# A change to a kernel

A Trainium2 kernel in raw Bass. Each change is traced through the code before it is run; then its result is given, and at the end why.

## The inputs

From the reference program:

~~~python
D_MODEL = 1024
BATCH = 1
SEQ = 256
DEPTH = 2
SSM_GROUP = 16
SSM_GROUPS = 32
SSM_WIDTH = SSM_GROUP * SSM_GROUPS
SSM_STATE = 64
N_HEADS = 8
HEAD_DIM = 64
V_DIM = 2 * HEAD_DIM
QK_WIDTH = N_HEADS * 2 * HEAD_DIM
ATTN_WIDTH = N_HEADS * V_DIM
Q_BLOCK = 128
ROPE_THETA = 10000.0
IN_COLS = SSM_WIDTH + 2 * QK_WIDTH + ATTN_WIDTH + 2 * D_MODEL
SPLITS = [SSM_WIDTH,
          SSM_WIDTH + QK_WIDTH,
          SSM_WIDTH + 2 * QK_WIDTH,
          SSM_WIDTH + 2 * QK_WIDTH + ATTN_WIDTH,
          SSM_WIDTH + 2 * QK_WIDTH + ATTN_WIDTH + D_MODEL]
D_FF = 2816
N_EXPERTS = 8
TOP_K = 2
N_DENSE = (DEPTH + 1) // 2
N_MOE = DEPTH // 2
EPS = 1e-6
SUBLN_EPS = 1e-5
kernel_name = 'hybrid_s5_diffattn_moe_trunk'
~~~

The reference program's inputs, by name, type and shape:

~~~text
x: float32 [1, 256, 1024]
positions: int32 [1, 256]
mix_norm: float32 [2, 1024]
w_in: float32 [2, 1024, 5632]
ssm_lambda_re: float32 [2, 32, 64]
ssm_lambda_im: float32 [2, 32, 64]
ssm_log_dt: float32 [2, 32]
ssm_b_re: float32 [2, 32, 64, 16]
ssm_b_im: float32 [2, 32, 64, 16]
ssm_c_re: float32 [2, 32, 16, 64]
ssm_c_im: float32 [2, 32, 16, 64]
ssm_d: float32 [2, 32, 16]
w_glu: float32 [2, 512, 512]
b_glu: float32 [2, 512]
lambda_q1: float32 [2, 64]
lambda_k1: float32 [2, 64]
lambda_q2: float32 [2, 64]
lambda_k2: float32 [2, 64]
subln: float32 [2, 128]
w_proj_ssm: float32 [2, 512, 1024]
w_proj_attn: float32 [2, 1024, 1024]
w_out: float32 [2, 1024, 1024]
ffn_norm: float32 [2, 1024]
dense_w_gate: float32 [1, 1024, 2816]
dense_w_up: float32 [1, 1024, 2816]
dense_w_down: float32 [1, 2816, 1024]
router_w: float32 [1, 1024, 8]
moe_w_gate: float32 [1, 8, 1024, 2816]
moe_w_up: float32 [1, 8, 1024, 2816]
moe_w_down: float32 [1, 8, 2816, 1024]
final_norm: float32 [1024]
~~~

## The kernel

This version passes the check below. Parts that the changes do not touch are left out, as marked.

~~~python
import math
from contextlib import ExitStack
import numpy as np
import concourse.bass as bass
from concourse import mybir
F32 = mybir.dt.float32
F32R = mybir.dt.float32r
BF16 = mybir.dt.bfloat16
I32 = mybir.dt.int32
U32 = mybir.dt.uint32
ALU = mybir.AluOpType
ACT = mybir.ActivationFunctionType
AX_X = mybir.AxisListType.X
P = 128
SEQ, D, DEPTH = 256, 1024, 2
NT = SEQ // P
KD = D // P
# ... lines 18 to 22 left out
BLK = SEQ // LAGS
# ... lines 24 to 73 left out
NB = 6
# ... lines 75 to 124 left out
TR = []
for _l in range(DEPTH):
    TR += [(_l, "h1", g) for g in range(4)]
    for _s in range(SEG):
        for _w, _h in mixer_mid(_l, _s) + mixer_tail(_l, _s):
            if _w in ("wT", "o", "oT", "bT", "tT"):
                TR.append((_l, _w, _h))
            if _w in ("qkT", "mT"):
                TR += [(_l, _w, 2 * _h), (_l, _w, 2 * _h + 1)]
# ... lines 134 to 143 stand in the diff
    ctx = ExitStack()
    with ctx:
        here = [(nc.sbuf_base + 63) // 64 * 64]
        def at(name, shape, dt, addr):
            return nc.alloc_sbuf_tensor_at(name, list(shape), dt, offset=addr)
# ... lines 149 to 161 left out
        def sem(name):
            return ctx.enter_context(nc.semaphore(name))
        x = sb("x_tok", [P, NT, D])
        a_hT = room(16384)
        hTh = at("hT_hi", [P, KD, SEQ], F32R, a_hT)
        hTl = at("hT_lo", [P, KD, SEQ], F32R, a_hT + 8192)
# ... lines 168 to 171 left out
        identb = sb("identb", [P, P], BF16)
# ... lines 173 to 212 left out
        a_q, a_k, a_v = room(8192), room(8192), room(8192)
# ... lines 214 to 216 left out
        a_att = room(6144)
# ... lines 218 to 222 left out
        grow = at("gain_row", [P, D], F32, a_q + 4096)
        xn = at("x_normed", [P, NT, D], F32, a_v)
# ... lines 225 to 240 left out
        SS = at("s5_states", [P, 2, 2, 4 * BLK], F32, a_rr + 8192)
# ... lines 242 to 245 left out
        Bl = [at(f"s5_b_powers{l}", [P, 2, PAIRS, LAGS, GCH], F32, (a_q, a_k)[l]) for l in range(DEPTH)]
# ... lines 247 to 249 left out
        ropeA = at("rope_a", [P, 512], F32, a_att)
        ropeB = at("rope_b", [P, 512], F32, a_att + 2048)
        ropeC = at("rope_c", [P, 512], F32, a_att + 4096)
        prob = at("prob", [P, 2, 384], F32, a_att)
        wT = at("attn_wT", [P, 384], F32, a_att + 3072)
        osq = sb("o_square_out", [P, 256])
        osb = at("o_tok", [P, 256], F32, a_att + 4608)
        Braw = at("s5_b_raw", [P, 2, PAIRS, GCH], F32, a_att + 2048)
        act_t = at("act_ff", [P, 2 * SEQ], F32, a_q)
        sg = at("silu_g", [P, 2 * SEQ], F32, a_q + 2048)
        aTh = at("actT_hi", [P, 2, 2, SEQ], F32R, a_u)
        aTl = at("actT_lo", [P, 2, 2, SEQ], F32R, a_yh)
        hsh = at("hsT_hi", [P, KD, P], F32R, a_k)
        hsl = at("hsT_lo", [P, KD, P], F32R, a_k + 4096)
        moe_act = at("eact_tok", [P, 512], F32, a_q)
        moe_sg = at("esilu_g", [P, 512], F32, a_q + 2048)
        bTh = at("eactT_hi", [P, 2, 4, P], F32R, a_hT)
        bTl = at("eactT_lo", [P, 2, 4, P], F32R, a_hT + 4096)
        rawx = at("w_raw_more", [P, 1, SLOT], F32, a_tab + 8192)
        whx = [at("w_hi_more0", [P, 1, SLOT], F32R, a_rr), at("w_hi_more1", [P, 1, SLOT], F32R, a_tab + 16384)]
# ... lines 270 to 276 stand in the diff
        mp = [a_tab]
        def rt(name, shape, dt=F32):
            a = mp[0]
# ... lines 280 to 285 left out
        lg = rt("logits", [P, NT, 8])
# ... lines 287 to 315 left out
        iota128 = rt("iota128", [P, P])
        iotai = rt("iota_int", [P, P], I32)
        pcol = rt("place_now", [P, NT])
# ... lines 319 to 343 left out
        PS = ctx.enter_context(nc.psum_tensor("psum", [P, 8, 512], F32))
        def bank(b):
            return PS[:, b, :]
        s_raw = [sem(f"raw_landed{p}") for p in range(NR)]
        s_hi, s_lo, s_used = sem("w_hi_ready"), sem("w_lo_ready"), sem("w_used")
        s_x0, s_set, s_cols, s_c, s_b = sem("x_landed"), sem("rows_landed"), sem("columns_landed"), sem("c_landed"), sem("b_landed")
        s_lam = sem("lambda_rows_landed")
        s_gf, s_rw, s_out = sem("final_gain_landed"), sem("router_landed"), sem("out_stored")
        s_pool, s_dve, s_actc = sem("pool_step"), sem("dve_step"), sem("act_step")
        s_const = sem("constants_ready")
        s_q1, s_lams, s_lame = sem("decay_angle_ready"), sem("lambda_sums_ready"), sem("lambda_exp_ready")
        s_ang, s_trig, s_dt = sem("angles_ready"), sem("trig_ready"), sem("dt_ready")
        s_bl, s_e, s_tmz, s_tm = sem("b_powers_ready"), sem("c_powers_ready"), sem("direct_zeroed"), sem("direct_landed")
        s_u4, s_zt = sem("u_lags_landed"), sem("z_landed")
        s_ss, s_rstd, s_xn = sem("norm_sum"), sem("norm_rstd_ready"), sem("x_normed_ready")
        s_gr, s_xf, s_ft = sem("gain_row_landed"), sem("x_summed"), sem("dense_down_written")
        s_tr, s_thi = sem("tr_written"), sem("tr_hi_taken")
        s_trf = [sem("tr_free_even"), sem("tr_free_odd")]
        s_acc, s_accA, s_accV = sem("acc_written"), sem("acc_taken_act"), sem("acc_taken_dve")
        s_rope = sem("roped")
        s_bu, s_buf, s_rot = sem("bu_written"), sem("bu_taken"), sem("turned_back")
        s_yc, s_yv = sem("y_products"), sem("y_taken")
        s_gsq, s_gin, s_gth, s_yg, s_ygh, s_ygl = (sem("gelu_square"), sem("gelu_inner"), sem("gelu_tanh_ready"),
                                                   sem("gelu_ready"), sem("yS_hi_ready"), sem("yS_lo_ready"))
        s_sc, s_nb, s_ex, s_w = sem("scores_written"), sem("exp_bias_ready"), sem("exp_ready"), sem("attn_w_ready")
        s_osq, s_ors, s_on = sem("o_squared"), sem("o_rstd_ready"), sem("o_normed")
        s_m = sem("m_ready")
        s_alo = sem("actT_lo_ready")
        s_gu, s_sg, s_act = sem("gate_up_written"), sem("silu_ready"), sem("act_ready")
        s_lg, s_route = sem("exp_second_ready"), sem("routed")
        s_M = sem("choices_ready")
# ... lines 375 to 380 stand in the diff
        GU0 = NJ
        USED0, USED_ROUND = 2 * USED_MIX + USED_FFN, SEG - NB
# ... lines 383 to 386 left out
        def used(seg, i, r=None):
# ... lines 388 to 402 left out
            if i in LAST_UP:
                return s_gu, r * NB + (GU0 + LAST_UP.index(i) + 1)
# ... lines 405 to 414 left out
        def freed(n, r=None):
            if r is None:
                return s_trf[n % 2], n // 2 + 1
            return s_trf[n % 2], r * (R_TR // 2) + (n // 2 + 1)
# ... lines 419 to 433 left out
        def act_split(act, seg, i, r=None, ahead=False):
# ... lines 435 to 451 left out
            nc.scalar.activation(split_of(seg, i)[0], raw_of(seg, i), ACT.Copy).then_inc(s_hi, 1)
        def dve_split(dve, seg, i, r=None, ahead=False):
            dve.wait_ge(s_hi, nslot(seg, i + (SEG + 1 if ahead else 1), r))
            h, l_ = split_of(seg, i)
            nc.vector.tensor_tensor(l_, raw_of(seg, i), h.bitcast(F32), ALU.subtract).then_inc(s_lo, 1)
# ... lines 457 to 469 left out
            def do(self, ins):
                ins.then_inc(self.s, 1)
                self.n += 1
            def settle(self):
                if self.r is None:
                    self.eng.wait_ge(self.s, self.n)
                else:
                    self.eng.wait_ge(self.s, self.r * self.per + self.n)
        block = ctx.enter_context(nc.Block())
        @block.sync
        def _(sp):
# ... lines 481 to 492 left out
            def load_gain(n):
                sp.dma_start(grow[:, :], t["gain_rows"][n:n + 1, :].to_broadcast([P, D])).then_inc(s_gr, 16)
# ... lines 495 to 513 left out
            def shift_direct(l):
                sp.wait_ge(s_tmz, l + 1)
                sp.wait_ge(*freed(TR_AT[l, "tT", 0]))
# ... lines 517 to 520 left out
            for seg in range(3):
                for i in range(SEG):
# ... lines 523 to 528 left out
                    if (seg, i) == (1, 5):
                        sp.wait_ge(s_xn, 8)
# ... lines 531 to 588 left out
        def _(pool):
# ... lines 590 to 599 left out
            nc.gpsimd.tensor_copy(identb[:, :], ident[:, :]).then_inc(s_const, 1)
            def norm_power(n):
                for q in range(NT):
                    pool.wait_ge(s_ss, NT * n + q + 1)
                    own.do(nc.gpsimd.tensor_scalar(mean[:, q:q + 1], stat[:, q:q + 1], 1.0 / D, EPS, ALU.mult, ALU.add))
# ... lines 605 to 607 left out
            for l in range(DEPTH):
                if l == 1:
                    pool.wait_ge(s_xn, 8)
# ... lines 611 to 625 left out
            own.do(nc.gpsimd.tensor_copy(iota128[:, :], iotai[:, :]))
            own.do(nc.gpsimd.tensor_copy(iota8[:, :], iotai[:, 0:8]))
            own.do(nc.gpsimd.affine_select(out=belowf[:, :], in_=belowf[:, :], compare_op=ALU.is_gt, fill=0.0,
                                           base=0, pattern=[[1, P]], channel_multiplier=-1))
            own.settle()
# ... lines 631 to 644 stand in the diff
                    if ready:
                        act.wait_ge(*ready(q))
                    nc.scalar.activation(outsq[2 * q if final else q][:, :], x[:, q, :], ACT.Square, accum_out=stat[:, q:q + 1]).then_inc(s_ss, 1)
# ... lines 648 to 651 left out
            def norm_hi(l, which):
                for g in range(4):
                    n = TR_AT[l, ("h1", "h2")[which], g]
                    q, kh = g // 2, g % 2
                    act.wait_ge(s_tr, n + 1)
                    nc.scalar.activation(hTh[:, 4 * kh:4 * kh + 4, q * P:(q + 1) * P],
                                         bank(4 + n % 2).rearrange("p (k n) -> p k n", n=P), ACT.Copy).then_inc(s_thi, 1)
# ... lines 659 to 667 left out
            def setup_taken(l, w, h):
                n = TR_AT[l, w, h]
                act.wait_ge(s_tr, n + 1)
                b = bank(4 + n % 2)
                if w == "bT":
                    i = nc.scalar.activation(Bt[:, h // 2, 8 * (h % 2):8 * (h % 2) + 8, :].rearrange("p q n -> p (q n)"), b, ACT.Copy)
                else:
                    i = nc.scalar.activation(TS[:, :, :].rearrange("p q n -> p (q n)"), b[:, 0:PAIRS * GCH], ACT.Copy)
                i.then_inc(s_trf[n % 2], 1)
            act_split(act, 0, 0)
            for l in range(DEPTH):
# ... lines 679 to 686 left out
                for s in range(SEG):
                    if s == 2:
                        if l:
                            act.wait_ge(s_zt, 16 * 32)
                        for q in range(2):
                            act.wait_ge(s_acc, 2 * B0 + q + 1)
                            nc.scalar.activation(uS[:, :, 2 * q:2 * q + 2, :].rearrange("p i c k -> p i (c k)"),
                                                 bank(q).rearrange("p (n i) -> p i n", i=LAGS), ACT.Copy).then_inc(s_accA, 1)
# ... lines 695 to 701 left out
                    if s in (12, 14):
                        b = 5 + (s - 12) // 2
                        for q in range(NT):
                            act.wait_ge(s_acc, 2 * (B0 + b) + q + 1)
                            nc.scalar.activation(v[:, q, (b - 5) * 512:(b - 4) * 512],
                                                 bank(2 * PAIR_OF[b] + q), ACT.Copy).then_inc(s_accA, 1)
# ... lines 708 to 716 left out
                    if 0 <= s - 18 < HEADS:
                        h = s - 18
                        n = TR_AT[l, "oT", h]
                        act.wait_ge(s_tr, n + 1)
                        if h == 0:
                            act.wait_ge(s_yc, QUADS * (l + 1))
                        nc.scalar.activation(yBh[:, h, :], bank(4 + n % 2)[:, 0:256], ACT.Copy,
                                             scale=subg[:, l:l + 1]).then_inc(s_thi, 1)
                    if 0 <= s - 17 < HEADS:
                        act.wait_ge(*freed(TR_AT[l, "o", s - 17]))
# ... lines 727 to 744 left out
                    if s == Z_LANDED_AT:
                        act.wait_ge(s_zt, 16 * 32 * (l + 1))
                        nc.scalar.activation(by_block(ySh), by_lag(zT), ACT.Copy, scale=0.5).then_inc(s_ygh, 1)
                    if s in (6, 8, 10, 12):
                        b = (s - 4) // 2
                        dst = qT if b < 3 else kT
                        for q in range(NT):
                            n = TR_AT[l, "qkT", 2 * b + q]
                            act.wait_ge(s_tr, n + 1)
                            h0 = ((b - 1) % 2) * 4
                            nc.scalar.activation(dst[:, h0:h0 + 4, q * P:(q + 1) * P],
                                                 bank(4 + n % 2).rearrange("p (h n) -> p h n", h=4), ACT.Copy).then_inc(s_trf[n % 2], 1)
                    if 0 <= s - 15 < HEADS:
                        h = s - 15
                        act.wait_ge(s_nb, HEADS * l + h + 1)
                        if h:
                            act.wait_ge(s_tr, TR_AT[l, "wT", h - 1] + 1)
# ... lines 762 to 769 left out
                    if s == 22:
                        act.wait_ge(s_yg, l + 1)
                        nc.scalar.activation(by_block(ySh), by_lag(zT), ACT.Copy, scale=0.25).then_inc(s_ygh, 1)
                    if s in (28, 30):
                        for g in (s - 28, s - 27):
                            n = TR_AT[l, "mT", g]
                            act.wait_ge(s_tr, n + 1)
                            nc.scalar.activation(hTh[:, 2 * g:2 * g + 2, :],
                                                 bank(4 + n % 2).rearrange("p (k n) -> p k n", k=2), ACT.Copy,
                                                 scale=0.5).then_inc(s_thi, 1)
                norm_sums(lambda q: (s_accV, ACCV_L * (l + 1) - NT + NT * q))
                if l == 1:
                    act.dma_start(rw[:, :, :], t["router_w"].rearrange("(c p) e -> p c e", p=P)).then_inc(s_rw, 16)
                    act.wait_ge(s_ss, 4 * NT)
                    act.dma_start(gfin[:, :], t["final_norm"].rearrange("(o d) -> o d", o=1).to_broadcast([P, D])).then_inc(s_gf, 16)
                norm_hi(l, 1)
                if l == 0:
                    split_ahead(act_split, act, seg, SEG - 1)
                    for j in range(NJ):
# ... lines 789 to 799 left out
                        nc.scalar.activation(aTh[:, j % 2], act_t[:, :].rearrange("p (k n) -> p k n", k=2),
                                             ACT.Copy).then_inc(s_thi, 1)
# ... lines 802 to 804 left out
                    norm_sums(lambda q: (s_xf, q + 1))
            act.wait_ge(s_rw, 16)
            nc.scalar.activation(rwh[:, :, :], rw[:, :, :], ACT.Copy).then_inc(s_rwh, 1)
# ... lines 808 to 820 stand in the diff
                def written(name):
                    n = TR0 + ROUND_TR.index(name)
                    act.wait_ge(s_tr, r * R_TR + (n + 1))
                    return bank(4 + n % 2)
                def act_hi(j):
                    b, n = written(f"act{j}"), block_width(j)
# ... lines 827 to 842 stand in the diff
                        act.wait_ge(s_gu, r * NB + (GU0 + j + 1))
                        act.wait_ge(s_act, r * NB + (GU0 + j))
                        nc.scalar.activation(moe_sg[:, 0:n], bank(2 + 4 * (j % 2))[:, 0:n], ACT.Silu).then_inc(s_sg, 1)
                act.wait_ge(s_used, r * USED_ROUND + (USED0 + USED_ROUND))
                for c in range(2):
                    nc.scalar.activation(ysh[:, c * 512:(c + 1) * 512], bank(c), ACT.Copy).then_inc(s_ysh, 1)
            norm_sums(lambda q: (s_xf, NT + q + 1), final=True)
        @block.vector
        def _(dve):
            own = Own(dve, s_dve)
            V = nc.vector
            def norm(n, q, halves=range(2)):
                dve.wait_ge(s_rstd, NT * n + q + 1)
                if q == 0:
                    dve.wait_ge(s_gr, 16 * (n + 1))
                for kh in halves:
                    cs = slice(kh * 512, (kh + 1) * 512)
                    V.scalar_tensor_tensor(xn[:, q, cs], x[:, q, cs], rstd[:, q:q + 1], grow[:, cs],
                                           ALU.mult, ALU.mult).then_inc(s_xn, 1)
# ... lines 862 to 960 left out
            def b_powers(l, part):
# ... lines 962 to 968 left out
                if part == 0:
# ... lines 970 to 972 left out
                    V.tensor_tensor(Bl[l][:, 0], x1, x2, ALU.subtract).then_inc(s_bl, 1)
# ... lines 974 to 1009 left out
            thi = [0]
            def lo_of(dst, src, hi, scale, n, last=True):
                i = V.scalar_tensor_tensor(dst, src, scale, hi.bitcast(F32), ALU.mult, ALU.subtract)
                if last:
                    i.then_inc(s_trf[n % 2], 1)
            def norm_lo(l, which, g):
                n = TR_AT[l, ("h1", "h2")[which], g]
                q, kh = g // 2, g % 2
                dve.wait_ge(s_thi, thi[0] + g + 1)
                at_ = (slice(None), slice(4 * kh, 4 * kh + 4), slice(q * P, (q + 1) * P))
                V.tensor_tensor(hTl[at_], bank(4 + n % 2).rearrange("p (k n) -> p k n", n=P), hTh[at_].bitcast(F32),
                                ALU.subtract).then_inc(s_trf[n % 2], 1)
# ... lines 1022 to 1029 left out
            def rope(l, b, q):
                blk = BLOCK_COUNT * l + b
                dve.wait_ge(s_acc, 2 * blk + q + 1)
                if b > 1 and q == 0:
                    dve.wait_ge(s_tr, TR_AT[l, "qkT", 2 * (b - 1) + 1] + 1)
# ... lines 1035 to 1098 left out
            for l in range(DEPTH):
# ... lines 1100 to 1108 left out
                for s in range(SEG):
                    kt = GELU_AT.get(s)
                    yb = bank(7)[:, (kt % 2) * 256:(kt % 2 + 1) * 256] if kt is not None else None
                    if 0 <= s - 17 < HEADS:
                        h = s - 17
                        n = TR_AT[l, "o", h]
                        dve.wait_ge(s_tr, n + 1)
                        if h:
                            dve.wait_ge(s_tr, TR_AT[l, "oT", h - 1] + 1)
                        V.tensor_copy(osb[:, :], bank(4 + n % 2)[:, 0:256]).then_inc(s_trf[n % 2], 1)
# ... lines 1119 to 1135 left out
                    if 0 <= s - 18 < HEADS:
# ... lines 1137 to 1139 left out
                        dve.wait_ge(s_thi, thi[0])
# ... lines 1141 to 1143 left out
                    if 0 <= s - 16 < HEADS:
                        h = s - 16
                        n = TR_AT[l, "wT", h]
                        dve.wait_ge(s_tr, n + 1)
                        if h:
                            dve.wait_ge(s_tr, TR_AT[l, "o", h - 1] + 1)
                        V.tensor_copy(wT[:, :], bank(4 + n % 2)[:, 0:384]).then_inc(s_trf[n % 2], 1)
# ... lines 1151 to 1168 left out
                    if s == Z_LANDED_AT:
                        dve.wait_ge(s_ygh, 2 * l + 1)
                        V.scalar_tensor_tensor(by_block(ySl), by_lag(zT), 0.5, by_block(ySh).bitcast(F32),
                                               ALU.mult, ALU.subtract).then_inc(s_ygl, 1)
# ... lines 1173 to 1193 left out
                    if s == 23:
                        dve.wait_ge(s_ygh, 2 * (l + 1))
                        V.scalar_tensor_tensor(by_block(ySl), by_lag(zT), 0.25, by_block(ySh).bitcast(F32), ALU.mult,
                                               ALU.subtract).then_inc(s_ygl, 1)
                    if s in (28, 30):
                        for g in (s - 28, s - 27):
                            n = TR_AT[l, "mT", g]
                            thi[0] += 1
                            dve.wait_ge(s_thi, thi[0])
# ... lines 1203 to 1222 left out
                if l == 0:
                    split_ahead(dve_split, dve, seg, SEG - 1)
                    for j in range(NJ):
# ... lines 1226 to 1243 left out
                        thi[0] += 1
                        dve.wait_ge(s_thi, thi[0])
                        V.tensor_tensor(aTl[:, j % 2].rearrange("p k n -> p (k n)"), act_t[:, :],
                                        aTh[:, j % 2].rearrange("p k n -> p (k n)").bitcast(F32),
                                        ALU.subtract).then_inc(s_alo, 1)
# ... lines 1249 to 1257 left out
                            dense_sum(q, c)
                    norm(2, 0)
                    norm_tail(1, 0)
# ... lines 1261 to 1268 stand in the diff
                        i.then_inc(s_S, 1)
                    else:
                        own.do(i)
            n = TR_AT[1, "logitsT", 0]
            dve.wait_ge(s_tr, n + 1)
            V.tensor_copy(lgT[0:EXPERTS, :], bank(4 + n % 2)[0:EXPERTS, 0:SEQ]).then_inc(s_trf[n % 2], 1)
            n = TR_AT[1, "logits", 0]
            dve.wait_ge(s_tr, n + 1)
            V.tensor_copy(lg[:, :, :], bank(4 + n % 2)[:, 0:16].rearrange("p (t e) -> p t e", t=NT)).then_inc(s_trf[n % 2], 1)
            dve.wait_ge(*freed(n))
# ... lines 1279 to 1285 left out
            V.tensor_tensor(ex2[:, :], top[:, :, 1], top[:, :, 0], ALU.subtract).then_inc(s_lg, 1)
            own.settle()
            dve.wait_ge(s_const, 2)
            for q in range(NT):
                own.do(V.tensor_scalar(oh1[:, q, :], iota8[:, :], topf[:, q, 0:1], None, ALU.is_equal))
                own.do(V.tensor_scalar(oh2[:, q, :], iota8[:, :], topf[:, q, 1:2], None, ALU.is_equal))
# ... lines 1292 to 1306 left out
            n = TR_AT[1, "places", 0]
            dve.wait_ge(s_tr, n + 1)
            own.do(V.scalar_tensor_tensor(placed[:, :, :].rearrange("p t e -> p (t e)"), bank(4 + n % 2)[:, 0:16], 1.0,
                                          M[:, :, :].rearrange("p t e -> p (t e)"), ALU.add, ALU.mult))
# ... lines 1311 to 1317 stand in the diff
            own.settle()
            own.do(V.tensor_scalar(rF[:, :], overc[:, 7:8], float(EXPERTS), None, ALU.add))
            for k in range(3):
                own.do(V.tensor_scalar(ohr[:, k, :], overc[:, :], float(k + 1), None, ALU.is_equal))
# ... lines 1322 to 1330 left out
            for k in range(3):
                one = ohr[:, k, :].rearrange("p (o e) -> p o e", o=1).to_broadcast([P, 1 + 2 * NT, 8])
# ... lines 1333 to 1344 left out
            own.do(V.tensor_copy(eI[:, :], eF[:, :]))
            own.settle()
# ... lines 1347 to 1361 stand in the diff
            own.do(V.memset(ST[:, :].bitcast(F32), 0.0))
            own.do(V.memset(ysh[:, :].bitcast(F32), 0.0))
            own.settle()
            V.memset(ysl[:, :].bitcast(F32), 0.0).then_inc(s_ysl, 2)
            def scattered(r, last=False):
                for k, (q, c, b) in enumerate(SCATTERS):
                    if last and k == 2:
                        V.tensor_copy(pcol[:, 0:1], rF[:, :]).then_inc(s_xf, 1)
# ... lines 1370 to 1374 left out
            THI0 = thi[0]
            with dve.Fori(0, rounds) as r:
                own.r = r
                his = [0]
# ... lines 1379 to 1385 stand in the diff
                    V.tensor_tensor(bTl[:, j % 2, 0:n // P].rearrange("p k n -> p (k n)"), bank(4 + t % 2)[:, 0:n],
                                    bTh[:, j % 2, 0:n // P].rearrange("p k n -> p (k n)").bitcast(F32),
                                    ALU.subtract).then_inc(s_trf[t % 2], 1)
                for i in range(SEG):
                    if i == 3:
                        scattered(r)
                        for q in range(NT):
# ... lines 1393 to 1398 stand in the diff
                        own.do(V.tensor_copy(gcol[:, :], gateR[:, :, bass.ds(r, 1)].rearrange("p t o -> p (t o)")))
                    if i in (7, 13, 19, 25):
                        act_lo((i - 7) // 6)
# ... lines 1402 to 1414 stand in the diff
                        dve.wait_ge(s_sg, r * NB + (GU0 + j + 1))
                        if j == 5:
                            dve.wait_ge(s_tr, r * R_TR + (TR0 + ROUND_TR.index("act4") + 1))
                        V.tensor_tensor(moe_act[:, 0:n], moe_sg[:, 0:n], bank(3 + 4 * (j % 2))[:, 0:n], ALU.mult).then_inc(s_act, 1)
                for c in range(2):
                    dve.wait_ge(s_ysh, r * 2 + (c + 1))
                    V.tensor_tensor(ysl[:, c * 512:(c + 1) * 512], bank(c), ysh[:, c * 512:(c + 1) * 512].bitcast(F32),
                                    ALU.subtract).then_inc(s_ysl, 1)
            assert own.n - base == own.per
            scattered(rounds, last=True)
            V.tensor_copy(pcol[:, 1:2], rF[:, :]).then_inc(s_xf, 1)
# ... lines 1426 to 1431 left out
        def _(pe):
            mm = nc.tensor.matmul
            def mm3(out, lh, ll, rh, rl, start, stop):
                mm(out, lh, rh, start=start, stop=False)
                mm(out, ll, rh, start=False, stop=False)
                return mm(out, lh, rl, start=False, stop=stop)
            def tr_bank(n):
                if n >= 2:
                    pe.wait_ge(*freed(n - 2))
                return bank(4 + n % 2)
            def tr_bank_r(r, name):
                n = TR0 + ROUND_TR.index(name)
                pe.wait_ge(*freed(n - 2, r))
                return bank(4 + n % 2)
            def transposes(dst, srcs):
                for k, s in enumerate(srcs):
                    i = nc.tensor.transpose(dst[:, k * P:(k + 1) * P], s, ident[:, :])
                i.then_inc(s_tr, 1)
            def idle_products(n, b=7):
                for _ in range(n):
                    mm(bank(b)[:, 0:P], identb[:, :], maskb[:, :], start=True, stop=True)
            def to_T(l, name, n):
                for g in range(4):
# ... lines 1455 to 1458 left out
                    pe.wait_ge(s_xn, 4 * n + g + 1)
                    transposes(b, [xn[:, q, k * P:(k + 1) * P] for k in range(4 * kh, 4 * kh + 4)])
            def setup(l, w, h):
# ... lines 1462 to 1480 left out
                i.then_inc(s_tr, 1)
            def between(l, todo):
                for what, h in todo:
                    if what == "scores":
                        if h == 0:
                            acc_free(l, 5)
                            pe.wait_ge(*freed(TR_AT[l, "qkT", 9]))
# ... lines 1488 to 1504 left out
                    elif what == "o":
                        b = tr_bank(TR_AT[l, "o", h])
                        pe.wait_ge(*freed(TR_AT[l, "wT", h]))
# ... lines 1508 to 1512 left out
                        mm(b[:, P:2 * P], wT[:, 2 * P:3 * P], vh[1], start=False, stop=True).then_inc(s_tr, 1)
# ... lines 1514 to 1525 left out
                    elif what == "bu":
                        if h == 0:
                            pe.wait_ge(s_u4, 16 * 32 * (l + 1))
                            pe.wait_ge(*freed(TR_AT[l, "bT", 2]))
                            pe.wait_ge(*freed(TR_AT[l, "bT", 3]))
# ... lines 1531 to 1540 left out
                    elif what == "y":
# ... lines 1542 to 1547 left out
                        for k in range(4):
                            p = 4 * h + k
                            S = SS[:, h % 2, :, k * BLK:(k + 1) * BLK]
# ... lines 1551 to 1568 left out
            for l in range(DEPTH):
# ... lines 1570 to 1575 left out
                for s in range(SEG - 2):
# ... lines 1577 to 1586 left out
                    if blk == U_BLOCK:
                        pe.wait_ge(*freed(TR_AT[l, "h1", 2 + h]))
# ... lines 1589 to 1592 left out
                    if blk == PA0:
                        pe.wait_ge(*freed(TR_AT[l, "oT", 3 + 4 * h]))
                    if blk == WO0:
                        pe.wait_ge(*freed(TR_AT[l, "mT", 1]))
# ... lines 1597 to 1634 left out
                pe.wait_ge(*freed(TR_AT[l, "mT", 3]))
# ... lines 1636 to 1648 left out
                if l:
                    pe.wait_ge(*freed(TR_AT[l, "h2", 3]))
                if l == 0:
                    def gate_up2(j):
                        for n, what in enumerate("gu"):
# ... lines 1654 to 1658 left out
                            for c in range(2):
                                cs = slice(c * P, (c + 1) * P)
                                for k in range(KD):
                                    if (j, n, c, k % 4) == (0, 0, 0, 0):
                                        pe.wait_ge(*freed(TR_AT[0, "h2", 2 + k // 4]))
# ... lines 1664 to 1690 left out
            b = tr_bank(TR_AT[1, "logitsT", 0])
# ... lines 1692 to 1694 left out
            i.then_inc(s_tr, 1)
            b = tr_bank(TR_AT[1, "logits", 0])
            pe.wait_ge(*freed(TR_AT[1, "logitsT", 0]))
# ... lines 1698 to 1700 left out
            i.then_inc(s_tr, 1)
            b = tr_bank(TR_AT[1, "places", 0])
            idle_products(28)
            pe.wait_ge(s_M, 1)
            mm(b[:, 0:8], below[:, :], Mb[:, 0, :], start=True, stop=False)
            mm(b[:, 8:16], onesb[:, :], Mb[:, 0, :], start=False, stop=False)
# ... lines 1707 to 1725 stand in the diff
                pe.wait_ge(s_ysl, r * 2 + 2)
                for q, c, b in SCATTERS:
                    tk, cs = slice(q * P, (q + 1) * P), slice(c * 512, (c + 1) * 512)
                    mm(bank(b), ST[:, tk], ysh[:, cs], start=True, stop=False)
                    mm(bank(b), ST[:, tk], ysl[:, cs], start=False, stop=True).then_inc(s_scat, 1)
            with pe.Fori(0, rounds) as r:
                def up(i):
                    kind, j, h = ROUND_SLOTS[i]
# ... lines 1734 to 1746 stand in the diff
                    for k in range(nk):
                        m = mm3(bank(2 + 4 * (j % 2) + "gu".index(kind))[:, 0:n], hsh[:, nk * h + k, :], hsl[:, nk * h + k, :],
                                H[:, k, :], L[:, k, :], start=(h == 0 and k == 0), stop=(nk * h + k == KD - 1))
                    m.then_inc(s_gu if i in LAST_UP else s_used, 1)
                def turn(j):
                    b = tr_bank_r(r, f"act{j}")
                    pe.wait_ge(s_act, r * NB + (GU0 + j + 1))
                    transposes(b, [moe_act[:, k * P:(k + 1) * P] for k in range(block_width(j) // P)])
                def down(i):
# ... lines 1756 to 1760 left out
                    pe.wait_ge(*freed(TR0 + ROUND_TR.index(f"act{j}"), r))
                    H, L = parts(3, i, 2)
                    for c in range(2):
                        for k in range(2):
                            kk = 2 * (d % 2) + k
                            m = mm3(bank(c), bTh[:, j % 2, kk, :], bTl[:, j % 2, kk, :], H[:, k, c * 512:(c + 1) * 512],
                                    L[:, k, c * 512:(c + 1) * 512], start=(d == 0 and k == 0),
                                    stop=(d == NJ - 1 and k == 1))
                    m.then_inc(s_used, 1)
                for i in range(SEG):
# ... lines 1771 to 1787 stand in the diff
                        up(i)
            idle_products(32, b=3)
            scatter(rounds)
def by_chunk(a, n):
    return a.reshape(DEPTH, n, P).transpose(2, 0, 1)
def inv_freq():
    return (10000.0 ** (-np.arange(0, HD, 2, dtype=np.float32) / HD)).astype(np.float32).reshape(1, -1)
SSM_ORDER = np.arange(SSM_W).reshape(CT, 4, 2, GCH).transpose(0, 2, 1, 3).reshape(-1)
# ... lines 1796 to 1813 left out
def ffn_slot(gate, up, down, what):
    kind, j = what
    if kind == "d":
        return slot_of(down, 2 * j, 2, 0, D)
# ... lines 1818 to 1862 left out
~~~

## The check

Each version is built for the chip and then run in the instruction-level simulator with its race detector on. The run must end, and the outputs must be finite and agree with the reference within bounds. A version can fail by a data race, a semaphore race, a deadlock, NaN or inf, wrong values, a read of memory that it has not written, or a refusal by the build. The simulator fills memory that was never written with NaN and refuses most reads of bytes that still belong to an earlier tile.

## Change 1, to the kernel above

~~~diff
--- before.py
+++ after.py
@@ -134,10 +134,9 @@
     TR += [(_l, "h2", g) for g in range(4)]
     if _l == 0:
         TR += [(1, _w, _h) for _j in FFN_SETUP for _part in FFN_SETUP[_j] for _w, _h in _part]
-    TR += [] if _l == 0 else [(1, "logitsT", 0), (1, "logits", 0), (1, "places", 0),
-                                                                    (1, "hs", 0), (1, "hs", 1)]
+    TR += [] if _l == 0 else [(1, "logitsT", 0), (1, "logits", 0), (1, "places", 0)]
 TR_AT = {what: n for n, what in enumerate(TR)}
-ROUND_TR = ["ST0", "ST1"] + [f"act{j}" for j in range(NB - 1)] + ["hs0", f"act{NB - 1}", "hs1"]
+ROUND_TR = ["ST0", "ST1"] + [f"act{j}" for j in range(NB)]
 def block_width(j):
     return 512 if j < NB - 1 else FF - 512 * (NB - 1)
 def trunk(nc, t):
@@ -270,7 +269,11 @@
         wlx = [at("w_lo_more0", [P, 1, SLOT], F32R, a_rr + 8192), at("w_lo_more1", [P, 1, SLOT], F32R, a_tab + 24576)]
         ysh = at("y_slots_hi", [P, D], F32R, a_yh)
         ysl = at("y_slots_lo", [P, D], F32R, a_yl)
-        S = at("select", [P, NT, P], F32, a_att)
+        S0 = at("select_first", [P, NT, P], F32, a_att)
+        S = at("select", [P, NT, P], BF16, a_hT + 12288)
+        xnh = at("x_normed_hi", [P, NT, D], BF16, a_q + 4096)
+        xnm = at("x_normed_mid", [P, NT, D], BF16, a_att + 2048)
+        xnl = at("x_normed_lo", [P, NT, D], BF16, a_hT + 8192)
         ST = at("selectT", [P, SEQ], F32R, a_att + 1024)
         gfin = at("final_gain", [P, D], F32, a_u)
         outt = at("out_tok", [P, NT, D], F32, a_k)
@@ -375,6 +378,8 @@
         s_rwh, s_rwl = sem("router_w_hi_ready"), sem("router_w_lo_ready")
         s_S, s_ysh, s_ysl, s_scat, s_scatv = sem("select_ready"), sem("y_hi_ready"), sem("y_lo_ready"), sem("scattered"), sem("scatter_taken")
         s_fin = sem("out_ready")
+        s_xh, s_xl = sem("x_normed_hi_ready"), sem("x_normed_pieces_ready")
+        s_S0, s_hsw, s_hsh, s_hsf = sem("first_select_ready"), sem("rows_gathered"), sem("rows_hi_taken"), sem("rows_taken")
         R_TR = len(ROUND_TR)
         TR0 = len(TR)
         USED_MIX, USED_FFN = 15, 2 * NJ - 1
@@ -631,14 +636,22 @@
             own.do(nc.gpsimd.tensor_copy(onesb[:, :], ones[:, :]))
             own.settle()
             nc.gpsimd.tensor_copy(below[:, :], belowf[:, :]).then_inc(s_const, 1)
+            pool.wait_ge(s_xh, NT)
+            pool.wait_ge(s_hsw, 2)
+            for q in range(NT):
+                own.do(nc.gpsimd.tensor_tensor(xn[:, q, :], xn[:, q, :], xnh[:, q, :], ALU.subtract))
+                own.settle()
+                own.do(nc.gpsimd.tensor_copy(xnm[:, q, :], xn[:, q, :]))
+                own.settle()
+                nc.gpsimd.tensor_tensor(xnl[:, q, :], xn[:, q, :], xnm[:, q, :], ALU.subtract).then_inc(s_xl, 1)
             norm_power(4)
         @block.scalar
         def _(act):
             own = Own(act, s_actc)
-            act.dma_start(grow[:, :], t["gain_rows"][0:1, :].to_broadcast([P, D])).then_inc(s_gr, 16)
             act.dma_start(cols[:, :], t["columns"]).then_inc(s_cols, 16)
             act.dma_start(posi[:, :], t["positions"]).then_inc(s_set, 16)
             act.dma_start(invf, t["rows"][:, 4 * DEPTH * HD:].to_broadcast([P, HD // 2])).then_inc(s_set, 16)
+            act.dma_start(grow[:, :], t["gain_rows"][0:1, :].to_broadcast([P, D])).then_inc(s_gr, 16)
             act.dma_start(rows_[:, 0:4 * DEPTH * HD], t["rows"][:, 0:4 * DEPTH * HD].to_broadcast([P, 4 * DEPTH * HD])).then_inc(s_lam, 16)
             def norm_sums(ready=None, final=False):
                 for q in range(NT):
@@ -808,13 +821,15 @@
             for i in range(RAHEAD):
                 act_split(act, 3, i, PROLOGUE)
             def hs_hi(b, g):
-                nc.scalar.activation(hsh[:, 4 * g:4 * g + 4, :], b.rearrange("p (k n) -> p k n", n=P), ACT.Copy).then_inc(s_thi, 1)
+                nc.scalar.activation(hsh[:, 4 * g:4 * g + 4, :], b.rearrange("p (k n) -> p k n", n=P), ACT.Copy).then_inc(s_hsh, 1)
             act.wait_ge(s_lg, 1)
             nc.scalar.activation(den[:, :], ex2[:, :], ACT.Exp).then_inc(s_lg, 1)
+            act.wait_ge(*(s_xn, 16))
+            for q in range(NT):
+                nc.scalar.activation(xnh[:, q, :], xn[:, q, :], ACT.Copy).then_inc(s_xh, 1)
             for g in range(2):
-                n = TR_AT[1, "hs", g]
-                act.wait_ge(s_tr, n + 1)
-                hs_hi(bank(4 + n % 2), g)
+                act.wait_ge(s_hsw, g + 1)
+                hs_hi(bank(2 + g), g)
             act.wait_ge(s_route, 1)
             rounds = act.value_load(rI[0:1, 0:1], min_val=EXPERTS, max_val=MAX_ROUNDS)
             with act.Fori(0, rounds) as r:
@@ -827,16 +842,14 @@
                     nc.scalar.activation(bTh[:, j % 2, 0:n // P, :], b[:, 0:n].rearrange("p (k n) -> p k n", n=P),
                                          ACT.Copy).then_inc(s_thi, 1)
                 for i in range(SEG):
+                    if i in (29, 31):
+                        act_hi(4 + (i - 29) // 2)
+                    if i in (30, 31):
+                        act.wait_ge(s_hsw, r * 2 + (2 + i - 29))
+                        hs_hi(bank(2 + i - 30), i - 30)
                     round_split(act_split, act, i, r)
                     if i in (7, 13, 19, 25):
                         act_hi((i - 7) // 6)
-                    if i == 29:
-                        act_hi(4)
-                    if i == 30:
-                        hs_hi(written("hs0"), 0)
-                    if i == 31:
-                        act_hi(5)
-                        hs_hi(written("hs1"), 1)
                     if i in LAST_UP:
                         j = LAST_UP.index(i)
                         n = block_width(j)
@@ -1261,8 +1274,11 @@
             dve.wait_ge(s_rwh, 1)
             V.tensor_tensor(rwl[:, :, :], rw[:, :, :], rwh[:, :, :].bitcast(F32), ALU.subtract).then_inc(s_rwl, 1)
             dve_split(dve, 3, 0, PROLOGUE)
-            def select():
-                own.settle()
+            def select(first=False):
+                own.settle()
+                if first:
+                    for q in range(NT):
+                        V.tensor_scalar(S0[:, q, :], iota128[:, :], pcol[:, q:q + 1], None, ALU.is_equal).then_inc(s_S0, 1)
                 for q in range(NT):
                     i = V.tensor_scalar(S[:, q, :], iota128[:, :], pcol[:, q:q + 1], None, ALU.is_equal)
                     if q:
@@ -1311,7 +1327,7 @@
             V.tensor_copy(cnt[:, :], bank(4 + n % 2)[:, 16:24]).then_inc(s_trf[n % 2], 1)
             dve.wait_ge(*freed(n))
             own.do(V.tensor_scalar(pcol[:, :], placed[:, :, 0], -1.0, None, ALU.add))
-            select()
+            select(first=True)
             own.do(V.tensor_scalar(over[:, :], cnt[:, :], float(P), None, ALU.is_gt))
             own.settle()
             own.do(V.tensor_tensor_scan(overc[:, :], ones[:, 0:8], over[:, :], 0.0, ALU.mult, ALU.add))
@@ -1347,15 +1363,13 @@
             V.tensor_copy(rI[:, :], rF[:, :]).then_inc(s_route, 1)
             dve.wait_ge(s_route, 1)
             rounds = dve.value_load(rI[0:1, 0:1], min_val=EXPERTS, max_val=MAX_ROUNDS)
-            def hs_lo(n, g):
-                V.tensor_tensor(hsl[:, 4 * g:4 * g + 4, :].rearrange("p k n -> p (k n)"), bank(4 + n % 2),
+            def hs_lo(g):
+                V.tensor_tensor(hsl[:, 4 * g:4 * g + 4, :].rearrange("p k n -> p (k n)"), bank(2 + g),
                                 hsh[:, 4 * g:4 * g + 4, :].rearrange("p k n -> p (k n)").bitcast(F32),
-                                ALU.subtract).then_inc(s_trf[n % 2], 1)
+                                ALU.subtract).then_inc(s_hsf, 1)
             for g in range(2):
-                n = TR_AT[1, "hs", g]
-                thi[0] += 1
-                dve.wait_ge(s_thi, thi[0])
-                hs_lo(n, g)
+                dve.wait_ge(s_hsh, g + 1)
+                hs_lo(g)
             for i in range(1, RAHEAD):
                 dve_split(dve, 3, i, PROLOGUE)
             own.do(V.memset(gcol[:, :], 0.0))
@@ -1379,7 +1393,7 @@
                 def hi_taken(name):
                     his[0] += 1
                     assert [w for w in ROUND_TR if w[:2] != "ST"][his[0] - 1] == name
-                    dve.wait_ge(s_thi, r * (2 + NB) + (THI0 + his[0]))
+                    dve.wait_ge(s_thi, r * NB + (THI0 + his[0]))
                     return TR0 + ROUND_TR.index(name)
                 def act_lo(j):
                     t, n = hi_taken(f"act{j}"), block_width(j)
@@ -1393,6 +1407,11 @@
                             n = TR0 + ROUND_TR.index(f"ST{q}")
                             dve.wait_ge(s_tr, r * R_TR + (n + 1))
                             V.tensor_copy(ST[:, q * P:(q + 1) * P], bank(4 + n % 2)[:, 0:P]).then_inc(s_trf[n % 2], 1)
+                    if i in (29, 31):
+                        act_lo(4 + (i - 29) // 2)
+                    if i in (30, 31):
+                        dve.wait_ge(s_hsh, r * 2 + (2 + i - 29))
+                        hs_lo(i - 30)
                     round_split(dve_split, dve, i, r)
                     if i == 4:
                         dve.wait_ge(s_scatv, r * 4 + 4)
@@ -1402,13 +1421,6 @@
                     if i == SEG // 2:
                         own.do(V.tensor_copy(pcol[:, :], placeR[:, :, bass.ds(r + 1, 1)].rearrange("p t o -> p (t o)")))
                         select()
-                    if i == 29:
-                        act_lo(4)
-                    if i == 30:
-                        hs_lo(hi_taken("hs0"), 0)
-                    if i == 31:
-                        act_lo(5)
-                        hs_lo(hi_taken("hs1"), 1)
                     if i in LAST_UP[:5] or i == 28:
                         j = LAST_UP.index(i) if i in LAST_UP else 5
                         n = block_width(j)
@@ -1707,19 +1719,26 @@
             mm(b[:, 8:16], below[:, :], Mb[:, 1, :], start=False, stop=False)
             mm(b[:, 16:24], onesb[:, :], Mb[:, 0, :], start=False, stop=False)
             mm(b[:, 16:24], onesb[:, :], Mb[:, 1, :], start=False, stop=True).then_inc(s_tr, 1)
-            def gather(b, g):
+            def gather(g):
+                parts3 = (xnh, xnm, xnl)
+                for part in parts3:
+                    for kk in range(4):
+                        k = 4 * g + kk
+                        for q in range(NT):
+                            i = mm(bank(2 + g)[:, kk * P:(kk + 1) * P], part[:, q, k * P:(k + 1) * P], S[:, q, :],
+                                   start=(part is xnh and kk == 0 and q == 0), stop=(part is xnl and kk == 3 and q == 1))
+                i.then_inc(s_hsw, 1)
+            idle_products(12)
+            pe.wait_ge(s_S0, NT)
+            for g in range(2):
                 for kk in range(4):
                     k = 4 * g + kk
                     for q in range(NT):
-                        i = mm(b[:, kk * P:(kk + 1) * P], xn[:, q, k * P:(k + 1) * P], S[:, q, :],
+                        i = mm(bank(2 + g)[:, kk * P:(kk + 1) * P], xn[:, q, k * P:(k + 1) * P], S0[:, q, :],
                                start=(kk == 0 and q == 0), stop=(kk == 3 and q == 1))
-                i.then_inc(s_tr, 1)
-            idle_products(12)
-            pe.wait_ge(s_S, 1)
-            for g in range(2):
-                gather(tr_bank(TR_AT[1, "hs", g]), g)
+                i.then_inc(s_hsw, 1)
             idle_products(20)
-            pe.wait_ge(*freed(TR_AT[1, "hs", 1]))
+            pe.wait_ge(s_hsf, 2)
             pe.wait_ge(s_route, 1)
             rounds = pe.value_load(rI[0:1, 0:1], min_val=EXPERTS, max_val=MAX_ROUNDS)
             def scatter(r):
@@ -1734,13 +1753,13 @@
                     n = block_width(j)
                     if kind == "g" and h == 0:
                         if j == 0:
-                            pe.wait_ge(*freed(TR0 - 2, r))
+                            pe.wait_ge(s_hsf, r * 2 + 1)
                         elif j == 1:
                             pe.wait_ge(s_scatv, r * 4 + 2)
                         else:
                             pe.wait_ge(s_act, r * NB + (GU0 + j - 1))
                     if (kind, j, h) == ("g", 0, 1):
-                        pe.wait_ge(*freed(TR0 - 1, r))
+                        pe.wait_ge(s_hsf, r * 2 + 2)
                     pe.wait_ge(s_lo, nslot(3, i, r) + 1)
                     nk = SLOT // n
                     H, L = parts(3, i, nk)
@@ -1771,17 +1790,19 @@
                     if i == 3:
                         scatter(r)
                         for q in range(NT):
-                            transposes(tr_bank_r(r, f"ST{q}"), [S[:, q, :]])
+                            b = tr_bank_r(r, f"ST{q}")
+                            mm(b[:, 0:P], S[:, q, :], identb[:, :], start=True, stop=True).then_inc(s_tr, 1)
                     if i in (7, 13, 19, 25):
                         turn((i - 7) // 6)
                     if i == 29:
                         turn(4)
                     if i == 30:
                         pe.wait_ge(s_S, r + 2)
-                        gather(tr_bank_r(r, "hs0"), 0)
+                        pe.wait_ge(s_xl, NT)
+                        gather(0)
                     if i == 31:
                         turn(5)
-                        gather(tr_bank_r(r, "hs1"), 1)
+                        gather(1)
                     if ROUND_SLOTS[i][0] == "d":
                         down(i)
                     else:
~~~

### Trace

1. Hunks, in order.
- TR loses ("hs",0/1); ROUND_TR becomes ST0, ST1, act0..act5, so R_TR goes from 10 to 8.
- Buffers: S0 f32 at a_att (1024 B); S bf16 at a_hT+12288 (512 B); xnh at a_q+4096, xnm at a_att+2048, xnl at a_hT+8192 (4096 B each).
- New semaphores s_xh, s_xl, s_S0, s_hsw, s_hsh, s_hsf.
- Pool builds xnm and xnl, changing xn in place. The ACT DMA of grow moves later.
- ACT builds xnh; hs_hi reads banks 2 and 3; in rounds, the act_hi/hs_hi work at i = 29..31 moves ahead of round_split.
- DVE: select(first), hs_lo from banks 2 and 3 incrementing s_hsf, and the same moves.
- PE: gather in three bf16 parts into bank(2+g), a first gather in f32 from S0, new waits on s_hsf, ST by a product with identb.

2. Do the new buffers overlap live data? a_att is 6144 B: S0 0..1024, ST 1024..2048, xnm 2048..6144, an exact fit. In a_hT, bTh and bTl take 0..8192, xnl 8192..12288, S 12288..12800. The last two lie on hTl, which the router products read. DVE writes S after `dve.wait_ge(s_tr, n + 1)` for places, issued on PE after the logits products, and matmuls complete in program order. Pool writes xnl after `pool.wait_ge(s_hsw, 2)`, later still. xnh covers exactly grow's 4096 B; ACT has `act.wait_ge(*(s_xn, 16))`, 4 increments for each of 4 norms, so the last use of grow is done. moe_act and moe_sg stop at a_q+4096.

3. Can Pool's in-place write of xn hurt a reader? The readers are PE (transposes and the f32 gather) and ACT (xnh). `s_xh, NT` and `s_hsw, 2` cover both. Between Pool's steps `own.settle()` stands. PE waits `s_xl, NT` before gather(0) in a round, and the last subtraction of each q follows its settles, so xnm is complete too. These are SBUF operands, legal for GpSimd. The pieces hold about 8 bits each, so the sum keeps f32 precision.

4. PE formerly waited `s_S, 1` before its first gather; now only `s_S0, NT`. Who orders bf16 S before the ST products at r=0, i=3? DVE writes S inside select(first), and later increments s_hsf in hs_lo and s_route. PE has `pe.wait_ge(s_hsf, 2)` and the s_route wait. The Trainium skill's SBUF/PSUM pages put the VectorE queue as strict FIFO, so those later increments come behind the writes of S. For r ≥ 1, the s_S wait at i=30 of the preceding round serves. The overwrite at i = SEG//2 is behind DVE's wait for ST1 at i=3.

5. Gather flags: start only at xnh, kk=0, q=0. That clears bank 2+g; kk=1..3 then overwrite on clear bits, and everything later adds. Output is 4 x 128 = 512 f32, one bank. ST: S.T @ identb, bf16 with bf16, gives the transpose, exact for 0/1.

6. Counters. s_hsw and s_hsh: 2 from the prologue, then at i=30 the wait is 2r+3 and at i=31 2r+4; r=0 gives 3, 4. s_hsf: round r needs 2r+1 for g h=0 and 2r+2 for h=1; r=0 gives 1, 2, r=3 gives 7, 8. s_thi per round: six act_hi, matching `r * NB`. R_TR = 8 is even, so freed(n-2, r) adds 4r, four frees per parity per round. For n = TR0, n-2 is the logits or places entry, and both are freed. All agree.

7. Deadlock from the moved blocks? ACT at i=30 stalls for gather(0). PE before that needs slots through 29, and with the prologue splitting RAHEAD slots ahead, those splits precede. At i=31 act_hi(5) needs turn(5), which needs s_act of j=5, given by DVE at i=28. No cycle in the printed lines.

8. Banks 2 and 3 against the up products. j=4 (even) uses banks 2 and 3. Gather(0) at i=30 follows turn(4) with `pe.wait_ge(s_act, r * NB + (GU0 + j + 1))`; DVE's j=4 product read bank 3 after s_sg, hence after Silu read bank 2. Free. In the next round, g0 into bank 2 waits 2r+1, and 2r+2 comes before the products into bank 3. Between rounds this is covered.

9. What of the last round? No next-round up follows. PE runs gather(1) into bank 3 at i=31, the remaining down slots, leaves the Fori, then `idle_products(32, b=3)`, which writes bank(3)[:, 0:128] with start=True. ACT reads bank 3 in hs_hi(bank 3, 1) and DVE reads it in hs_lo(1). Which PE wait lies after gather(1)? down of j=5 waits freed(act5); on DVE `act_lo(4 + (i - 29) // 2)` at i=31 makes that increment before `hs_lo(i - 30)`, so it orders neither hs_hi(1) nor hs_lo(1).

10. Can the weight wait order it? The slot counts (33 tiles of 1024x256 per expert) put d5 last, at i=32. Its split is made RAHEAD slots earlier. With `for i in range(1, RAHEAD)` RAHEAD is evidently 2 or more, so DVE's split of slot 32 falls at i ≤ 30, before hs_lo(1). With RAHEAD of 1 it would fall after hs_lo(1) and order the read; round_split and the value are left out. The left-out lines of down cannot name s_hsf or s_hsh, which are new names. The s_ysl wait that follows hs_lo(1) on DVE is in scatter(rounds), after the idle products.

11. Was this safe before? Bank 3 then last held j=4's up result, read by DVE before s_act, which turn(4) waited for; the hs gathers lived in banks 4 and 5. The change moves the last gather under the idle products and adds no wait there. The skill's PSUM page says any two engines on one bank and quadrant must be kept apart by semaphores. The down matmuls probably take longer than the two reads, so values may come out right (that hsT is never used), but nothing orders the accesses.

12. The remaining idle_products(12) and (20) use bank 7, away from 2 and 3. The grow DMA move keeps its s_gr increment and its consumers wait for it.

13. Weighing: memory, counters and arithmetic close. The one open pair is PE's write to bank 3 after the last round against hs_hi(1) on ACT and hs_lo(1) on DVE. It is expected to be reported as a data race, unless the left-out split schedule happens to order it.

Verdict before the run: it fails with a data race (chance of passing: 20 in 100).

### Result

The version failed with a data race.

~~~text
PsumBankConflict: PSUM bank conflict (core 0): PE WRITE(psum) and the earlier DVE READ(psum) both use PSUM bank 3, partitions 0-31, and nothing orders them: the earlier instruction is DVE instruction #1320 and engine PE is only synchronized with DVE instructions through #1319.
Prior Instruction I-4313 : DVE TensorTensor wait:S[rows_hi_taken]>=R[DVE_tmp_4310] out=[dt.float32r@hsT_lo_134_set+512:[[1024, 128], [1, 512]]] in=[dt.float32@psum_set+1536:[[4096, 128], [1, 512]], dt.float32@hsT_hi_133_set+512:[[1024, 128], [1, 512]]] op=AluOpType.subtract  update:S[rows_taken]++1
Current Instruction I-9889 :  PE Matmult out=[dt.float32@psum_set+1536:[[4096, 128], [1, 128]]] in=[dt.bfloat16@maskb_57_set:[[128, 128], [1, 128]], dt.bfloat16@identb_56_set:[[128, 128], [1, 128]]] start_tensor_calc=True stop_tensor_calc=True tile_size=(128, 128) tile_position=(0, 0) 
~~~

## Trying a fix

Step 9 found it: I-9889 is the PE product of `idle_products(32, b=3)`, and DVE #1320 (I-4313) is the last `hs_lo(1)`, reading bank 3. PE has seen DVE only through #1319. A wait on `s_hsf`, counted past the last round, is missing.

~~~diff
--- before.py
+++ after.py
@@ -1808,4 +1808,5 @@
                     else:
                         up(i)
+            pe.wait_ge(s_hsf, rounds * 2 + 2)
             idle_products(32, b=3)
             scatter(rounds)
~~~

The prologue adds 2 to `s_hsf` and every round 2 more, so `rounds * 2 + 2` includes the last `hs_lo(1)`. DVE waits `s_hsh` before it, which orders the ACT read too. Both reads depend only on gathers already issued, so no cycle appears. `scatter(rounds)` already uses a count of this form. The remaining risk is a later fault hidden so far, such as at the reused buffers in the final norm; it looks small. Chance of passing: 88 in 100.

The patched version passed the check.

The pass confirms that the wait orders the idle products behind the last `hs_lo(1)` and, through its `s_hsh` wait, behind ACT's read; the patched version was not run on a chip. It cures the fault, giving up the idle products' overlap with these reads. Bank 7, the helper's default, is another place: `turn(5)` waits for its last reader. "Both reads depend only on gathers already issued" is false: `act_lo(5)` precedes `hs_lo(1)` and needs `turn(5)`, also issued.

## Why change 1 failed

The Trainium skill's PSUM page gives the rule: two engines on one bank and the same quadrant must be ordered. Before the change bank 3 last held j=4's up result, whose reader `turn(4)` waited for, and the gathers used banks 4 and 5. On a chip an overlap in time would raise `PSUM_COLLISION` by that page; whether the down products always outlast the reads is not run.

The trace in hindsight. Step 9 decided it. Step 10 rested on left-out lines (`round_split`, the value of `RAHEAD`), and the first result settles it: a split awaited after `hs_lo(1)` would have carried PE past that read. The ACT read `hs_hi(1)`, also named in step 9, is not in the message; the wait on `s_hsf` covers it too.

Step 4 is false in "SBUF/PSUM pages put the VectorE queue as strict FIFO": the PSUM page says so, the SBUF page does not. The recounts hold: `R_TR` from 10 to 8, the `s_hsf` waits of 7 and 8 at r=3, 33 slots. The passing run shows no second fault.

To carry over. When a change moves a loop's results to another PSUM bank, check code after the loop that reads or writes that bank from another engine: waits at the head of the next trip do not cover the last trip.
